# A change to a kernel

A Trainium2 kernel in raw Bass. Each change is traced through the code before it is run; then its result is given, and at the end why.

## The inputs

From the reference program:

~~~python
D_MODEL = 1024
BATCH = 1
SEQ = 256
DEPTH = 2
N_A_LAYERS = DEPTH // 2
N_B_LAYERS = DEPTH - N_A_LAYERS
D_FF = 2816
EPS = 1e-6
NEG = -1e30
M_HEADS = 8
M_DV = D_MODEL // M_HEADS
M_DQK = M_DV // 2
M_CHUNK = 64
N_QH = 16
N_KVH = 4
HEAD_DIM = 64
CMP_BLOCK = 32
CMP_STRIDE = 16
CMP_HIDDEN = 256
SEL_BLOCK = 64
SEL_TOPK = 16
WINDOW = 512
Q_BLOCK = 64
FORCE_SCORE = 1e4
N_MIXERS = 4
BLOCK_Q = 128
LN_EPS = 1e-5
RMS_EPS = 1e-6
DN_ALPHA = (2 * DEPTH) ** 0.25
DN_BETA = (8 * DEPTH) ** -0.25
ROPE_THETA = 500000.0
ROPE_FRACTION = 4
FOX_HEADS = 8
FOX_HEAD_DIM = D_MODEL // FOX_HEADS
DSA_HEADS = 8
DSA_HEAD_DIM = D_MODEL // DSA_HEADS
DSA_ROPE_DIM = DSA_HEAD_DIM // ROPE_FRACTION
DSA_NOPE_DIM = DSA_HEAD_DIM - DSA_ROPE_DIM
DSA_KV_RANK = 128
IDX_HEADS = 8
IDX_DIM = 64
IDX_ROPE_DIM = IDX_DIM // ROPE_FRACTION
TOPK_MAX = 256
RWKV_HEAD_DIM = 64
RWKV_HEADS = D_MODEL // RWKV_HEAD_DIM
RWKV_DECAY_LORA = 64
RWKV_AAA_LORA = 64
RWKV_GN_EPS = 64e-5
RET_HEADS = 4
def setup_inputs(seed=0):
    out = dict(first_inputs(seed))
    for name, value in second_inputs(seed + 1).items():
        if name != "x":
            out[name + "_2"] = value
    return out
def setup_inputs(seed=0):
    import zlib
    import numpy as np
    out = dict(_drawn_inputs(seed))
    spreads = {}
    factors = {'ffn_norm': 2.954,
     'a_g_head': 5.048,
     'kv_norm': 8.0,
     'cmp_pe': 8.0,
     'k_norm': 8.0,
     'b_q_norm': 8.0,
     'dsa_kv_norm_g_2': 8.0}
    for name, (base, spread) in spreads.items():
        noise = np.random.default_rng([zlib.crc32(name.encode()), seed]).standard_normal(out[name].shape)
        drawn = base * np.exp(spread * noise) if base else spread * noise
        out[name] = jnp.asarray(drawn.astype(out[name].dtype))
    for name, factor in factors.items():
        out[name] = (out[name] * factor).astype(out[name].dtype)
    return out
~~~

## The kernel

This version passes the check below. Parts that the changes do not touch are left out, as marked.

~~~python
from contextlib import ExitStack
import numpy as np
import concourse.bass as bass
from concourse import mybir
F32 = mybir.dt.float32
F32R = mybir.dt.float32r
U32 = mybir.dt.uint32
I32 = mybir.dt.int32
ALU = mybir.AluOpType
ACT = mybir.ActivationFunctionType
AX = mybir.AxisListType.X
P = 128
D = 1024
T = 256
KT = D // P
NT = T // P
# ... lines 17 to 19 left out
EPS = 1e-6
LN_EPS = 1e-5
ALPHA = (2 * 2) ** 0.25
BIG = 1e30
# ... lines 24 to 27 left out
QH, KVH, HD = 16, 4, 64
NCMP = 15
C_ID = 0
C_CAUS = 128
C_CMASK = C_CAUS + 256
C_CKEEP = C_CMASK + 64
# ... lines 34 to 71 left out
def program(nc, a, out):
    A_CHUNK, B_CHUNK = "A", "B"
    stages = {
        "mlstm": (a["a_w_in"][0], [(A_CHUNK, 2048, 272), (A_CHUNK, 2320, 384), (A_CHUNK, 2704, 384),
                                   (A_CHUNK, 1024, 512), (A_CHUNK, 1536, 512), (B_CHUNK, 0, 512), (B_CHUNK, 512, 512)]),
        "kv": (a["kv_w"], [(A_CHUNK, 0, 512), (A_CHUNK, 512, 512), (A_CHUNK, 1024, 512)]),
        "nsa": (a["b_w_in"][0], [(A_CHUNK, 0, 512), (A_CHUNK, 512, 512), (A_CHUNK, 1024, 48)]),
        "fox": (a["fox_w_in_2"], [(A_CHUNK, 2736, 344), (A_CHUNK, 2048, 344), (A_CHUNK, 2392, 344), (B_CHUNK, 3080, 512),
# ... lines 80 to 88 left out
    first_piece, first_chunk, pieces = {}, {}, []
    n_chunks = 0
    for name in order:
        first_piece[name] = len(pieces)
        first_chunk[name] = n_chunks
        if name.startswith("ffn"):
            pieces += [None] * (3 * NI + (4 if name == "ffn2" else 0))
        elif name in outs:
            pieces += out_pieces(outs[name])
        else:
# ... lines 99 to 105 stand in the diff
            return ctx.enter_context(nc.sbuf_tensor(name, shape, dt))
        def sem(name):
            return ctx.enter_context(nc.semaphore(name))
        PS = ctx.enter_context(nc.psum_tensor("PS", [P, 8, 512], F32))
# ... lines 110 to 114 left out
        XH = sb("XH", [P, KT, T], F32R)
        XL = sb("XL", [P, KT, T], F32R)
        xs_at = (nc.sbuf_base + 31) // 32 * 32
        xs = sb("xs", [P, NT, D])
        gh_at = (nc.sbuf_base + 31) // 32 * 32
        GH = sb("GH", [P, 2, T], F32R)
# ... lines 121 to 127 left out
        scr = sb("scr", [P, 1024])
        con = sb("con", [P, C_ALL])
        par = sb("par", [P, P])
        qgain = sb("qgain", [P, 1])
        w2s = sb("w2s", [P, 2, 2, HD])
        bif = sb("bif", [HEADS, 3])
        ss = sb("ss", [P, 32])
# ... lines 135 to 137 left out
        rr = sb("rr", [P, 32])
        lns = sb("lns", [P, 8])
        sn = sb("sn", [P, 2])
        rn = sb("rn", [P, 2])
        ri = sb("ri", [P, 2])
        r2 = sb("r2", [P, 2])
        nmin = sb("nmin", [P, 96])
        zsum = sb("zsum", [P, 96])
        rz = sb("rz", [P, 96])
        n_cm = sb("n_cm", [P, 3 * 32])
# ... lines 148 to 154 left out
        ident = con[:, C_ID:C_ID + P]
        caus = con[:, C_CAUS:C_CAUS + 256]
        zcol = con[:, C_CAUS:C_CAUS + 1]
        cmask = con[:, C_CMASK:C_CMASK + 64].rearrange("p (t n) -> p t n", t=NT)
        ckeep = con[:, C_CKEEP:C_CKEEP + 64].rearrange("p (t n) -> p t n", t=NT)
# ... lines 160 to 176 left out
        KTS, VTS, KB, VB, v_k, v_kd, v_cd, v_ct, v_sc, v_scT = carve(
            0, 2 * KVH * T, 2 * NT * T, KVH * 64, 2 * KVH * P, 1024, 2048, 2048, 2048, 256, 256)
        KTS = KTS.rearrange("p (b h t) -> p b h t", b=2, h=KVH)
        VTS = VTS.rearrange("p (b t d) -> p b t d", b=2, t=NT)
        KB = KB.rearrange("p (h n) -> p h n", h=KVH)
        VB = VB.rearrange("p (h k n) -> p h k n", h=KVH, k=2)
# ... lines 183 to 194 left out
        MIX = AW - 4096
        t_S, t_PT = carve(MIX, 2048, 2048)
        wide = t_S
# ... lines 198 to 206 left out
        t_S = t_S.rearrange("p (b j s) -> p b j s", b=2, j=4)
        t_PT = t_PT.rearrange("p (b s j t) -> p b s j t", b=2, s=2, j=4)
        n_qT, n_gt, n_cs, n_cpT = carve(keep, 2048, 96, 1024, 1024)
        n_qT = n_qT.rearrange("p (k t) -> p k t", k=KT)
        n_gt = n_gt.rearrange("p (t c) -> p t c", t=NT)
        n_cs = n_cs.rearrange("p (t h n) -> p t h n", t=NT, h=QH)
        n_cpT = n_cpT.rearrange("p (t g q) -> p t g q", t=NT, g=KVH)
# ... lines 214 to 240 left out
        lo_done = sem("lo_done")
        used = sem("used")
# ... lines 243 to 246 left out
        root_out = sem("root_out")
# ... lines 248 to 264 left out
        chunk_act = sem("chunk_act")
        chunk_dve = sem("chunk_dve")
# ... lines 267 to 270 left out
        by_act = sem("by_act")
# ... lines 272 to 278 left out
        s_ready = sem("s_ready")
        masked = sem("masked")
        expd = sem("expd")
        scaled = sem("scaled")
        pt_ps = sem("pt_ps")
        pt_act = sem("pt_act")
        pt_dve = sem("pt_dve")
        pv_done = sem("pv_done")
        z_raw = sem("z_raw")
        z_hi = sem("z_hi")
        z_ready = sem("z_ready")
        cs_ps = sem("cs_ps")
        cs_neg = sem("cs_neg")
# ... lines 292 to 297 stand in the diff
        ol_ready = sem("ol_ready")
# ... lines 299 to 305 stand in the diff
        gains = {"ffn0": R_FFN, "ffn1": R_FFN + 8, "ffn2": R_FFN + 16, "ffn3": R_FFN + 24, "mlstm": R_MIX,
                 "nsa": R_MIX + 8, "kv": R_KV, "mlstm_out": R_HEAD}
# ... lines 308 to 333 left out
        for_act_names = ["abs0", "block0", "block1", "abs1", "ln00", "ln01", "ln10", "ln11"]
        for_act_no = {name: k + 1 for k, name in enumerate(for_act_names)}
# ... lines 336 to 346 stand in the diff
        in_ffn2 = ("ct0", "ct1", "ct2", "ct3", "kt0", "kt1", "kt2", "kt3", "c0", "c0T", "kcmp", "kcmpT", "c1", "c1T", "vcmp")
# ... lines 348 to 351 left out
        def chunk_end(stage, c):
            return first_piece[stage] + sum(2 if n * KT > PIECE else 1 for _, _, n in stages[stage][1][:c + 1])
# ... lines 354 to 364 left out
            return 3 * i + 4 + inserted(f, i + 2) if i < NI - 1 else 3 * i + 2 + inserted(f, NI)
# ... lines 366 to 373 stand in the diff
            return c0 + skip - 2064, n - skip, skip
# ... lines 375 to 382 left out
        def place(j, w):
            return 512 * (j % 2) + w * (j // 2)
        index_parts = [(0, (0, 2, 4, 6)), (0, (1, 3, 5, 7)), (1, (0, 2)), (1, (4, 6)), (1, (1, 3)), (1, (5, 7))]
        def second_tiles(u):
            return sum(unit_t[:u + 1])
        O_ps = PS[:, 6:8, :].rearrange("p b (k t) -> p (b k) t", t=P)
# ... lines 389 to 485 left out
        def _(pe):
# ... lines 487 to 491 left out
            def product(o, terms, start, stop):
                for i, (xh, xl, wh, wl) in enumerate(terms):
                    mm(o, xl, wh, start=start and i == 0, stop=False, skip_group_check=True)
                    mm(o, xh, wl, start=False, stop=False, skip_group_check=True)
                for i, (xh, _, wh, _) in enumerate(reversed(terms)):
                    last = mm(o, xh, wh, start=False, stop=stop and i == len(terms) - 1, skip_group_check=True)
                return last
# ... lines 499 to 512 left out
            def first_products(o, name, t, banks, los=(0, 0)):
                for i, (w, ks) in enumerate(banks):
                    if los[i]:
                        pe.wait_ge(lo_done, los[i])
                    pe.wait_ge(turned_hi, 4 * turns.index(name) + 2 * t + w + 1)
                    for j, (k, wh, wl) in enumerate(ks):
                        xh = XH[:, k, t * P:t * P + P]
                        mm(o, xh, wl, start=i == 0 and j == 0, stop=False, skip_group_check=True)
                        mm(o, xh, wh, start=False, stop=False, skip_group_check=True)
            def last_products(o, name, t, w, ks, stop):
                for j, (k, wh, _) in enumerate(ks):
                    pe.wait_ge(x_ready, x_at(name, t, k))
                    last = mm(o, XL[:, k, t * P:t * P + P], wh, start=False, stop=stop and j == len(ks) - 1,
                              skip_group_check=True)
                return last
# ... lines 528 to 675 left out
            def parts_n(p, k, n):
                return (whi[:, p % SLOTS, 0:k * n].rearrange("p (k n) -> p k n", k=k),
                        wlo[:, p % SLOTS, 0:k * n].rearrange("p (k n) -> p k n", k=k))
# ... lines 679 to 705 left out
            def side(name):
# ... lines 707 to 709 left out
                    pe.wait_ge(side_act, looks(back, "act"))
# ... lines 711 to 756 stand in the diff
                    t, g = i // 2, i % 2
                    w = P * (t + 1)
                    if t:
                        pe.wait_ge(masked, 4 * (u0 + 2))
                        pe.wait_ge(chunk_dve, first_chunk[stage] + len(stages[stage][1]))
                    for j in range(4):
                        at = score_at(i, j)
                        last = scores(score_bank(i)[:, at:at + w], t, g, 0, j, w)
                    last.then_inc(s_ready, 1)
                def turn_p(i):
# ... lines 767 to 777 left out
                def value(i):
                    u, t, g = u0 + i, i // 2, i % 2
                    pe.wait_ge(pt_act, u + 1)
                    if t:
                        pe.wait_ge(pt_dve, second_tiles(u))
                    values(t, g, 0, t_PT[:, u % 2, :, :, :]).then_inc(pv_done, 1)
# ... lines 784 to 811 left out
                def values(t, g, b, PT):
                    for j in range(4):
                        for s in range(t + 1):
                            last = mm(O_ps[:, 4 * g + j, :], V(s, 4 * g + j), PT[:, s, j, :],
                                      start=s == 0, stop=s == t, skip_group_check=True)
                    return last
# ... lines 818 to 921 left out
            def compressing(i, t):
# ... lines 923 to 930 left out
                elif (i, t) == (6, 0):
                    o = side("kcmp")
                    for k in range(2):
                        last = mm(o[:, 0:HD], v_scT[:, k, :], w2s[:, 0, k, :], start=k == 0, stop=k == 1,
                                  skip_group_check=True)
                    last.then_inc(side_ps, 1)
                elif (i, t) == (7, 0):
                    o = side("kcmpT")
                    pe.wait_ge(side_src, src_no["kcmpT"])
                    tr(o[:, 0:P], v_kc, ident).then_inc(side_ps, 1)
# ... lines 941 to 944 left out
                elif (i, t) == (9, 0):
                    o = side("vcmp")
                    for g in range(KVH):
                        for k in range(2):
                            last = mm(o[:, g * HD:g * HD + HD], v_rep[:, k, g, :, :],
# ... lines 950 to 996 stand in the diff
            chunk("fox", 1)
            pe.wait_ge(chunk_act, first_chunk["fox"] + 1)
            pe.wait_ge(chunk_dve, first_chunk["fox"] + 1)
# ... lines 1000 to 1072 left out
            def index_products(i):
                t, heads = index_parts[i]
                o, w = side(f"idx{i}"), P * (t + 1)
                for j, hh in enumerate(heads):
                    half = slice(64 * (hh % 2), 64 * (hh % 2) + 64)
                    last = mm(o[:, j * w:j * w + w], d_qiT[half, hh // 2, t * P:t * P + P], d_kiT[half, 0:w],
                              start=True, stop=True, skip_group_check=True)
                last.then_inc(side_ps, 1)
# ... lines 1081 to 1087 stand in the diff
                for k in (2 * j, 2 * j + 1):
                    for t in range(NT):
                        last = tr(PS[:, q_bank[j], (k % 2) * T + t * P:(k % 2) * T + t * P + P],
                                  xs[:, t, k * P:k * P + P], ident)
                last.then_inc(q_ps, 1)
            for i in range(4, 6):
                index_products(i)
            pe.wait_ge(qT_act, 4)
            pe.wait_ge(qT_dve, 4)
# ... lines 1097 to 1117 left out
        def _(act):
# ... lines 1119 to 1121 left out
            def link(ins):
                steps[0] += 1
                ins.then_inc(act_step, 1)
                act.wait_ge(act_step, steps[0])
# ... lines 1126 to 1128 left out
            def split_to(p_end):
                for p in range(split[0], min(p_end, NP)):
                    hi(p, pieces[p][1] if pieces[p] else PIECE)
                split[0] = max(split[0], min(p_end, NP))
# ... lines 1133 to 1164 left out
                def exps(t, i):
                    if t == 0:
                        act.wait_ge(a_ready, n0 + i + 1)
                    else:
                        act.wait_ge(used, p0 + in_piece(f, i) + 2)
                    A(ffe[:, t, :], PS[:, 4 + t, 0:FC], ACT.Sigmoid, scale=rn[:, t:t + 1]).then_inc(exp_done, 1)
# ... lines 1171 to 1192 left out
            def even_bank(stage, c):
                split_to(min(chunk_end(stage, c) + AHEAD, first_piece["dsa_out"] + (4 if c == 5 else 1))
                         if stage == "dsa" else chunk_end(stage, c) + AHEAD)
                act.wait_ge(chunk_ps, first_chunk[stage] + c + 1)
                return bank_of(stage, c, 0)
            def side(name):
                act.wait_ge(side_ps, made(side_no[name]))
# ... lines 1200 to 1224 stand in the diff
                    c = 4 * u + j
                    act.wait_ge(masked, c + 1)
                    A(t_S[:, u % 2, j, 0:w], t_S[:, u % 2, j, 0:w], ACT.Exp, scale=-1.0, bias=nmin[:, c:c + 1],
                      accum_out=zsum[:, c:c + 1]).then_inc(expd, 1)
            def first_of_pt(stage, i):
                u = unit0[stage] + i
                act.wait_ge(pt_ps, u + 1)
                A(t_PT[:, u % 2, 0, :, :].rearrange("p j t -> p (j t)"), PS[:, 4 + i if i < 2 else 4, :], ACT.Copy)\
                    .then_inc(pt_act, 1)
            def z_parts(stage):
                def finish(t, _):
                    act.wait_ge(z_raw, 2 * (zstage[stage] - 1) + t + 1)
                    A(XH[:, :, t * P:t * P + P], z_mix, ACT.Copy).then_inc(z_hi, 1)
# ... lines 1238 to 1330 left out
            def compressing(i, t):
# ... lines 1332 to 1350 left out
                elif (i, t) == (8, 1):
                    o = side("c1T")
                    for k in range(2):
                        src = o[:, k * P:k * P + P].rearrange("p (g n) -> p g n", g=KVH)
                        last = A(v_rep[:, k, :, :, :], src.unsqueeze(2).to_broadcast([P, KVH, 4, 32]), ACT.Copy)
# ... lines 1356 to 1382 stand in the diff
            o = even_bank("fox", 0)
            A(f_f[:, 0, :], o[:, 336:344], ACT.Copy)
            A(f_v[:, 0, 688:1024], o[:, 0:336], ACT.Copy).then_inc(chunk_act, 1)
            o = even_bank("fox", 1)
            A(f_v[:, 0, 0:344], o[:, 0:344], ACT.Copy).then_inc(chunk_act, 1)
            def silu_sigmoid(stage, c, m):
                o = even_bank(stage, c)
                A(f_gate[:, m:m + 2, :], two(o), ACT.Sigmoid)
                act.wait_ge(used, chunk_end(stage, c))
# ... lines 1392 to 1488 left out
        def _(dve):
# ... lines 1490 to 1492 left out
            def link(ins):
                steps[0] += 1
                ins.then_inc(dve_step, 1)
                dve.wait_ge(dve_step, steps[0])
# ... lines 1497 to 1500 left out
            def split_to(p_end):
                for p in range(split[0], min(p_end, NP)):
                    lo(p, pieces[p][1] if pieces[p] else PIECE)
                split[0] = max(split[0], min(p_end, NP))
# ... lines 1505 to 1518 left out
            def mean_square(w, n, eps, of=ss):
                link(V.tensor_scalar(rv[:, 0:w], of[:, 0:w], 1.0 / n, eps, ALU.mult, ALU.add))
# ... lines 1521 to 1541 left out
            def two(x):
                return x.rearrange("p (m t) -> p m t", m=2)
# ... lines 1544 to 1607 left out
            def odd_bank(stage, c):
                split_to(chunk_end(stage, c) + AHEAD)
                dve.wait_ge(used, chunk_end(stage, c))
                return bank_of(stage, c, 1)
# ... lines 1612 to 1656 stand in the diff
                                           1.0, BIG * 4, ALU.add, ALU.min, nmin[:, 4 * u + j:4 * u + j + 1])\
                        .then_inc(masked, 1)
            def scale_four(stage, i):
                u, w = unit0[stage] + i, P * (i // 2 + 1)
                dve.wait_ge(expd, 4 * u + 4)
                link(V.reciprocal(rz[:, 4 * u:4 * u + 4], zsum[:, 4 * u:4 * u + 4]))
                for j in range(4):
                    V.tensor_scalar(t_S[:, u % 2, j, 0:w], t_S[:, u % 2, j, 0:w], rz[:, 4 * u + j:4 * u + j + 1],
                                    None, ALU.mult).then_inc(scaled, 1)
# ... lines 1666 to 1669 left out
            def low_of_z(stage, t, z):
                dve.wait_ge(z_hi, 2 * zstage[stage] + t + 1)
                V.tensor_tensor(XL[:, :, t * P:t * P + P], z, XH[:, :, t * P:t * P + P].bitcast(F32), ALU.subtract)\
                    .then_inc(z_ready, 1)
# ... lines 1674 to 1864 left out
            def compressing(i, t):
# ... lines 1866 to 1913 left out
                elif (i, t) == (9, 0):
                    o = side("vcmp")
                    for j in range(4):
                        q = slice(32 * j, 32 * j + 32)
                        last = V.tensor_copy(VB[q, :, j // 2, HD * (j % 2):HD * (j % 2) + HD],
# ... lines 1919 to 1971 stand in the diff
            o = odd_bank("fox", 0)
            V.tensor_copy(f_f[:, 1, :], o[:, 336:344])
            V.tensor_copy(f_v[:, 1, 688:1024], o[:, 0:336]).then_inc(chunk_dve, 1)
            o = odd_bank("fox", 1)
            V.tensor_copy(f_v[:, 1, 0:344], o[:, 0:344]).then_inc(chunk_dve, 1)
            def silu_gate(stage, c, m):
                if stage == "fox":
                    split_to(chunk_end(stage, c) + AHEAD)
                dve.wait_ge(chunk_act, first_chunk[stage] + c + 1)
# ... lines 1981 to 2091 left out
            V.tensor_copy(xs[:, 1, 512:1024], bank_of("dsa", 3, 1)).then_inc(chunk_dve, 1)
# ... lines 2093 to 2170 left out
def kernel(**inputs):
# ... lines 2172 to 2182 left out
    args["con"] = nc.dram_tensor("con_dram", arr.shape, F32, kind="ExternalInput").ap()
# ... lines 2184 to 2187 left out
~~~

## The check

Each version is built for the chip and then run in the instruction-level simulator with its race detector on. The run must end, and the outputs must be finite and agree with the reference within bounds. A version can fail by a data race, a semaphore race, a deadlock, NaN or inf, wrong values, a read of memory that it has not written, or a refusal by the build. The simulator fills memory that was never written with NaN and refuses most reads of bytes that still belong to an earlier tile.

## Change 1, to the kernel above

~~~diff
--- before.py
+++ after.py
@@ -99,7 +99,7 @@
             w, chunks = stages[name]
             for _, c0, n in chunks:
                 pieces += chunk_pieces(w, c0, n)
-            n_chunks += len(chunks)
+            n_chunks += 0 if name == "nsa" else len(chunks)
     NP = len(pieces)
     with ExitStack() as ctx:
         def sb(name, shape, dt=F32):
@@ -292,6 +292,17 @@
         cs_exp = sem("cs_exp")
         q_norm = sem("q_norm")
         q_ps = sem("q_ps")
+        n_ps = sem("n_ps")
+        n_in = sem("n_in")
+        n_const = sem("n_const")
+        n_score = sem("n_score")
+        n_least = sem("n_least")
+        n_exp = sem("n_exp")
+        n_scaled = sem("n_scaled")
+        n_turned = sem("n_turned")
+        n_pt_act = sem("n_pt_act")
+        n_pt_dve = sem("n_pt_dve")
+        n_sum = sem("n_sum")
         qT_act = sem("qT_act")
         qT_dve = sem("qT_dve")
         for_act = sem("for_act")
@@ -299,7 +310,7 @@
         uv_done = sem("uv_done")
         idx_acc = sem("idx_acc")
         out_sent = sem("out_sent")
-        roots = ["ffn0", "mlstm", "head", "ffn1", "kv", "keys", "kcmp", "nsa", "q", "ffn3", "ln00", "ln01", "ckv",
+        roots = ["ffn0", "mlstm", "head", "ffn1", "kv", "keys", "kcmp", "nsa", "q0", "q1", "ffn3", "ln00", "ln01", "ckv",
                  "ln10", "ln11"]
         norms = ["ffn0", "mlstm", "ffn1", "kv", "nsa", "ffn3"]
         turns = ["ffn0", "mlstm", "mlstm_out", "ffn1", "kv", "ffn2", "nsa", "ffn3", "fox", "dsa"]
@@ -336,11 +347,8 @@
         by_act_names = ["log0", "og", "fh0", "c0", "fh1", "c1", "gates", "log1", "ln00", "ln01", "ln10", "ln11"]
         by_act_no = {name: k + 1 for k, name in enumerate(by_act_names)}
         src_no = {name: k + 1 for k, name in enumerate(sources)}
-        unit0 = {"nsa": 0, "fox": 16, "dsa": 20}
-        units = {"nsa": [(t, g, b) for t in range(NT) for g in range(KVH) for b in range(2)],
-                 "fox": [(t, g, 0) for t in range(NT) for g in range(2)],
-                 "dsa": [(t, g, 0) for t in range(NT) for g in range(2)]}
-        unit_t = [t for st in ("nsa", "fox", "dsa") for t, _, _ in units[st]]
+        unit0 = {"fox": 0, "dsa": 4}
+        unit_t = [0, 0, 1, 1] * 2
         zstage = {"nsa": 0, "fox": 1, "dsa": 2}
         def looks(k, who):
             return sum(1 for _, w in sides[:k + 1] if w == who)
@@ -366,8 +374,25 @@
         def turn_bank(name, t, w):
             if name == "mlstm_out":
                 return 4 + 2 * t + w
-            return w if t and name != "dsa" else 6 + w
+            return w if t and name not in ("nsa", "dsa") else 6 + w
         q_bank = (0, 1, 4, 5)
+        n_units = [(0, g, None) for g in range(KVH)] + [(1, g, b) for g in range(KVH) for b in range(2)]
+        n_ident, n_later = GH[:, 0, 0:P], GH[:, 0, P:2 * P]
+        def n_bank(t, c):
+            return ((4, 5, 0), (1, 2, 3))[t][c]
+        def n_rows(k):
+            return (8, P) if k < KVH else (4, T)
+        def n_cols(k):
+            at = 8 * k if k < KVH else 4 * k + 4 * KVH
+            return slice(at, at + n_rows(k)[0])
+        def n_slot(k, b, j):
+            return 4 * (j % 2) + 2 * b + j // 2 if k < KVH else 2 * (j % 2) + j // 2
+        def n_score_banks(k):
+            n, w = n_rows(k)
+            return PS[:, 2 * (k % 2):2 * (k % 2) + 2, :].rearrange("p b n -> p (b n)").rearrange("p (j s) -> p j s", j=n)
+        def n_weights(k):
+            n, w = n_rows(k)
+            return wide[:, 1024 * (k % 2):1024 * (k % 2) + 1024].rearrange("p (j s) -> p j s", j=n)
         def og_part(c):
             _, c0, n = stages["mlstm"][1][c]
             skip = 16 if c0 == 2048 else 0
@@ -711,46 +736,6 @@
                 if back >= 0 and looks(back, "dve"):
                     pe.wait_ge(side_dve, looks(back, "dve"))
                 return side_bank(name)
-            def attend(stage, scores, values, finish=None):
-                todo, u0 = units[stage], unit0[stage]
-                def score(i):
-                    t, g, b = todo[i]
-                    u, w = u0 + i, P * (todo[i][0] + 1)
-                    if i >= 2:
-                        pe.wait_ge(masked, 4 * (u - 1))
-                    bank = PS[:, 2 * (u % 2):2 * (u % 2) + 2, :].rearrange("p b n -> p (b n)")
-                    for j in range(4):
-                        last = scores(bank[:, place(j, w):place(j, w) + w], t, g, b, j, w)
-                    last.then_inc(s_ready, 1)
-                def turn_p(i):
-                    u, t = u0 + i, todo[i][0]
-                    pe.wait_ge(scaled, 4 * (u + 1))
-                    if u:
-                        pe.wait_ge(pt_act, u)
-                    if second_tiles(u - 1) and u:
-                        pe.wait_ge(pt_dve, second_tiles(u - 1))
-                    for s in range(t + 1):
-                        for j in range(4):
-                            last = tr(PS[:, 4 + s, j * P:j * P + P], t_S[:, u % 2, j, s * P:s * P + P], ident)
-                    last.then_inc(pt_ps, 1)
-                def value(i):
-                    u, (t, g, b) = u0 + i, todo[i]
-                    pe.wait_ge(pt_act, u + 1)
-                    if t:
-                        pe.wait_ge(pt_dve, second_tiles(u))
-                    if i and todo[i - 1][0] != t:
-                        if finish:
-                            finish(0)
-                        pe.wait_ge(z_ready, 2 * zstage[stage] + 1)
-                    values(t, g, b, t_PT[:, u % 2, :, :, :]).then_inc(pv_done, 1)
-                score(0)
-                for i in range(len(todo)):
-                    if i + 1 < len(todo):
-                        score(i + 1)
-                    if i:
-                        value(i - 1)
-                    turn_p(i)
-                value(len(todo) - 1)
             def attend_four(stage, scores, values, fill, uv=None):
                 u0, name = unit0[stage], f"{stage}_out"
                 def score(i):
@@ -950,47 +935,141 @@
                                       w2s[:, 1, k, :], start=k == 0, stop=k == 1, skip_group_check=True)
                     last.then_inc(side_ps, 1)
             ffn(2, compressing)
-            for c in range(3):
-                chunk("nsa", c)
-            pe.wait_ge(q_norm, 1)
-            for j in range(4):
-                for k in (2 * j, 2 * j + 1):
-                    for t in range(NT):
-                        last = tr(PS[:, 4 + j, (k % 2) * T + t * P:(k % 2) * T + t * P + P],
-                                  xs[:, t, k * P:k * P + P], ident)
+            def n_chunk(t, c):
+                n, end = stages["nsa"][1][c][2], chunk_end("nsa", c)
+                o = PS[:, n_bank(t, c), 0:n]
+                if t == 0:
+                    pe.wait_ge(lo_done, end)
+                if c == 0:
+                    banks = []
+                    for w in range(2):
+                        wh, wl = parts_n(end - 2 + w, 4, n)
+                        banks.append((w, [(4 * w + k, wh[:, k, :], wl[:, k, :]) for k in range(4)]))
+                    first_products(o, "nsa", t, banks)
+                    for w, ks in banks:
+                        last = last_products(o, "nsa", t, w, ks, w == 1)
+                        if t == 1:
+                            last.then_inc(used, 1)
+                else:
+                    ps = [(end - 2, 4), (end - 1, 4)] if c == 1 else [(end - 1, 8)]
+                    for i, (p, kn) in enumerate(ps):
+                        wh, wl = parts_n(p, kn, n)
+                        last = product(o, [(XH[:, kn * i + k, t * P:t * P + P], XL[:, kn * i + k, t * P:t * P + P],
+                                            wh[:, k, :], wl[:, k, :]) for k in range(kn)],
+                                       start=i == 0, stop=i == len(ps) - 1)
+                        if t == 1:
+                            last.then_inc(used, 1)
+                if t == 0:
+                    last.then_inc(n_ps, 1)
+            def q_turned(t, half, bank):
+                for k in range(4):
+                    kk = 4 * half + k
+                    last = tr(PS[:, bank, k * P:k * P + P], xs[:, t, kk * P:kk * P + P], ident)
                 last.then_inc(q_ps, 1)
-            pe.wait_ge(qT_act, 2)
-            pe.wait_ge(qT_dve, 2)
-            for t in range(NT):
+            def cmp_scores(t, bank):
                 for k in range(KT):
-                    last = mm(PS[:, t, 64 * k:64 * k + 64], n_qT[:, k, t * P:t * P + P], KB[:, k // 2, :],
+                    last = mm(PS[:, bank, 64 * k:64 * k + 64], n_qT[:, k, t * P:t * P + P], KB[:, k // 2, :],
                               start=True, stop=True, skip_group_check=True)
                 last.then_inc(cs_ps, 1)
-            def turn_cmp():
-                pe.wait_ge(cs_neg, 2)
-                for t in range(NT):
-                    for g in range(KVH):
-                        last = tr(PS[:, 4 + t, g * P:g * P + P], n_cs[:, t, 4 * g:4 * g + 4, :], ident)
-                    last.then_inc(cs_ps, 1)
-                pe.wait_ge(cs_exp, 2)
-                pe.wait_ge(cs_neg, 3)
-            turn_cmp()
-            def n_scores(o, t, g, b, j, w):
-                half = slice(64 * (j % 2), 64 * (j % 2) + 64)
-                return mm(o, n_qT[half, 2 * g + j // 2, t * P:t * P + P], KTS[half, b, g, 0:w], start=True, stop=True,
-                          skip_group_check=True)
-            def n_values(t, g, b, PT):
-                if b == 0:
+            def cmp_turned(t, bank):
+                pe.wait_ge(cs_neg, 2 * t + 2)
+                for g in range(KVH):
+                    last = tr(PS[:, bank, g * P:g * P + P], n_cs[:, t, 4 * g:4 * g + 4, :], ident)
+                last.then_inc(cs_ps, 1)
+            def cmp_values(t):
+                pe.wait_ge(cs_exp, 2 * t + 2)
+                for g in range(KVH):
                     for jj in range(2):
-                        mm(O_ps[:, 2 * g + jj, :], VB[:, g, jj, :], n_cpT[:, t, g, :], start=jj == 0, stop=False,
+                        last = mm(O_ps[:, 2 * g + jj, :], VB[:, g, jj, :], n_cpT[:, t, g, :], start=False,
+                                  stop=True, skip_group_check=True)
+                last.then_inc(n_sum, 1)
+            def n_scores(k):
+                t, g, one = n_units[k]
+                if k == 0:
+                    pe.wait_ge(n_const, 1)
+                    pe.wait_ge(n_in, 4)
+                elif k == 1:
+                    pe.wait_ge(n_in, 6)
+                else:
+                    pe.wait_ge(n_exp, k - 1)
+                if k == KVH:
+                    pe.wait_ge(qT_act, 2)
+                    pe.wait_ge(qT_dve, 2)
+                o, (n, w) = n_score_banks(k), n_rows(k)
+                for m in range(2):
+                    mm(o[:, n // 2 * m:n // 2 * m + n // 2, P * t:P * t + P], n_ident,
+                       n_later.unsqueeze(1).to_broadcast([P, n // 2, P]), start=True, stop=False, skip_group_check=True)
+                for b in range(2) if one is None else (one,):
+                    for j in range(4):
+                        half = slice(64 * (j % 2), 64 * (j % 2) + 64)
+                        last = mm(o[:, n_slot(k, b, j), :], n_qT[half, 2 * g + j // 2, t * P:t * P + P],
+                                  KTS[half, b, g, 0:w], start=False, stop=True, skip_group_check=True)
+                last.then_inc(n_score, 1)
+            def n_turn(k):
+                t, _, one = n_units[k]
+                pe.wait_ge(n_scaled, k + 1)
+                if k:
+                    pe.wait_ge(n_pt_act, k)
+                    pe.wait_ge(n_pt_dve, k)
+                for x in range(2):
+                    for j in range(4):
+                        p_ = n_weights(k)[:, n_slot(k, x, j), :] if one is None else                             n_weights(k)[:, n_slot(k, one, j), x * P:x * P + P]
+                        last = tr(PS[:, 4 + x, j * P:j * P + P], p_, ident)
+                last.then_inc(n_turned, 1)
+            def n_values(k):
+                t, g, one = n_units[k]
+                pe.wait_ge(n_pt_act, k + 1)
+                pe.wait_ge(n_pt_dve, k + 1)
+                if k == KVH:
+                    pe.wait_ge(z_ready, 1)
+                for x in range(2):
+                    b, s = (x, 0) if one is None else (one, x)
+                    for par_ in range(2):
+                        mm(O_ps[64 * par_:64 * par_ + 64, 2 * g:2 * g + 2, :], VTS[:, b, s, HD * g:HD * g + HD],
+                           t_PT[:, k % 2, x, par_:4:2, :], start=g % 2 == 0 and b == 0 and x == 0, stop=False,
                            skip_group_check=True)
-                for s in range(t + 1):
-                    for par_ in range(2):
-                        last = mm(O_ps[64 * par_:64 * par_ + 64, 2 * g:2 * g + 2, :],
-                                  VTS[:, b, s, HD * g:HD * g + HD], PT[:, s, par_:4:2, :], start=False,
-                                  stop=b == 1 and s == t, skip_group_check=True)
-                return last
-            attend("nsa", n_scores, n_values)
+            n_chunk(0, 0)
+            for w in range(2):
+                turn_h("nsa", 1, w)
+            n_chunk(0, 1)
+            n_chunk(0, 2)
+            n_chunk(1, 0)
+            pe.wait_ge(q_norm, 1)
+            for half in range(2):
+                q_turned(0, half, 6 + half)
+            n_chunk(1, 1)
+            pe.wait_ge(qT_act, 1)
+            pe.wait_ge(qT_dve, 1)
+            cmp_scores(0, 4)
+            n_chunk(1, 2)
+            n_scores(0)
+            n_scores(1)
+            pe.wait_ge(q_norm, 2)
+            for half in range(2):
+                q_turned(1, half, 6 + half)
+            for k in range(len(n_units)):
+                if k + 2 < len(n_units):
+                    n_scores(k + 2)
+                if k == 0:
+                    pe.wait_ge(cs_neg, 1)
+                n_turn(k)
+                if k:
+                    n_values(k - 1)
+                if k == 0:
+                    pe.wait_ge(qT_act, 2)
+                    pe.wait_ge(qT_dve, 2)
+                    cmp_scores(1, 7)
+                elif k == 2:
+                    pe.wait_ge(cs_neg, 3)
+                    cmp_turned(0, 7)
+                    pe.wait_ge(cs_exp, 2)
+                elif k == KVH:
+                    cmp_values(0)
+                elif k == len(n_units) - 2:
+                    pe.wait_ge(n_exp, k + 1)
+                    cmp_turned(1, 2 * (k % 2))
+            n_values(len(n_units) - 1)
+            cmp_values(1)
             out_stage("nsa_out")
             ffn(3)
             chunk("fox", 0)
@@ -1081,7 +1160,7 @@
             for i in range(4):
                 index_products(i)
             chunk("dsa", 4)
-            pe.wait_ge(q_norm, 2)
+            pe.wait_ge(q_norm, 3)
             pe.wait_ge(chunk_act, first_chunk["dsa"] + 4)
             pe.wait_ge(chunk_dve, first_chunk["dsa"] + 4)
             for j in range(4):
@@ -1200,25 +1279,6 @@
                 return side_bank(name)
             def two(x):
                 return x.rearrange("p (m t) -> p m t", m=2)
-            def attend(stage, finish):
-                todo, u0 = units[stage], unit0[stage]
-                def exps(i):
-                    u, w = u0 + i, P * (todo[i][0] + 1)
-                    for j in range(4):
-                        c = 4 * u + j
-                        act.wait_ge(masked, c + 1)
-                        A(t_S[:, u % 2, j, 0:w], t_S[:, u % 2, j, 0:w], ACT.Exp, scale=-1.0, bias=nmin[:, c:c + 1],
-                          accum_out=zsum[:, c:c + 1]).then_inc(expd, 1)
-                exps(0)
-                for i in range(len(todo)):
-                    if i + 1 < len(todo):
-                        exps(i + 1)
-                    act.wait_ge(pt_ps, u0 + i + 1)
-                    A(t_PT[:, (u0 + i) % 2, 0, :, :].rearrange("p j t -> p (j t)"), PS[:, 4, :], ACT.Copy)\
-                        .then_inc(pt_act, 1)
-                    if i and todo[i - 1][0] != todo[i][0]:
-                        finish(0, u0 + i)
-                finish(1, u0 + len(todo))
             def exps_four(stage, i):
                 u, w = unit0[stage] + i, P * (i // 2 + 1)
                 for j in range(4):
@@ -1356,27 +1416,83 @@
                     last.then_inc(side_act, 1)
             ffn(2, compressing)
             turn("nsa")
+            A(n_ident, ident, ACT.Copy)
+            A(n_later, caus[:, P:2 * P], ACT.Copy).then_inc(n_const, 1)
             root_of("nsa")
-            for c in (0, 1):
-                o = even_bank("nsa", c)
-                A(xs[:, 0, 512 * c:512 * c + 512], o, ACT.Identity, scale=rn[:, 0:1]).then_inc(chunk_act, 1)
-            o = even_bank("nsa", 2)
-            A(n_gt[:, 0, :], o[:, 0:48], ACT.Identity, scale=rn[:, 0:1]).then_inc(chunk_act, 1)
-            act.wait_ge(chunk_act, first_chunk["nsa"] + 3)
-            act.wait_ge(chunk_dve, first_chunk["nsa"] + 3)
+            first = first_piece["nsa"]
+            def n_landed(t, c):
+                if t == 0:
+                    act.wait_ge(n_ps, c + 1)
+                else:
+                    act.wait_ge(used, chunk_end("nsa", c))
+                return PS[:, n_bank(t, c), :]
+            def q_in(t, c):
+                o, cols = n_landed(t, c), slice(512 * c, 512 * c + 512)
+                A(xs[:, t, cols], o, ACT.Identity, scale=rn[:, t:t + 1])
+                if t:
+                    act.wait_ge(root_out, roots.index("q0") + 1)
+                A(scr[:, cols], o, ACT.Square, scale=rn[:, t:t + 1]).then_inc(n_in, 1)
+            def gates_in(t):
+                o = n_landed(t, 2)
+                A(n_gt[:, t, :], o[:, 0:48], ACT.Identity, scale=rn[:, t:t + 1]).then_inc(n_in, 1)
+            def q_gained(t, bank):
+                A(n_qT[:, 0:4, t * P:t * P + P], PS[:, bank, :].rearrange("p (k t) -> p k t", k=4), ACT.Identity,
+                  scale=qgain[:, 0:1]).then_inc(qT_act, 1)
+            def cmp_exp(t):
+                act.wait_ge(cs_neg, 2 * t + 1)
+                A(n_cs[:, t, :, :], n_cs[:, t, :, :], ACT.Exp, scale=-1.0).then_inc(cs_exp, 1)
+            def cmp_out(t, bank):
+                act.wait_ge(cs_ps, 2 * t + 2)
+                A(n_cpT[:, t, :, :].rearrange("p g q -> p (g q)"), PS[:, bank, :], ACT.Copy).then_inc(cs_exp, 1)
+            def n_exps(k):
+                if k >= 2:
+                    act.wait_ge(n_turned, k - 1)
+                act.wait_ge(n_least, k + 1)
+                o, c = n_score_banks(k), n_cols(k).start
+                for j in range(n_rows(k)[0]):
+                    last = A(n_weights(k)[:, j, :], o[:, j, :], ACT.Exp, scale=-1.0, bias=nmin[:, c + j:c + j + 1],
+                             accum_out=zsum[:, c + j:c + j + 1])
+                last.then_inc(n_exp, 1)
+            def n_first_of_pt(k):
+                act.wait_ge(n_turned, k + 1)
+                A(t_PT[:, k % 2, 0, :, :].rearrange("p j t -> p (j t)"), PS[:, 4, :], ACT.Copy).then_inc(n_pt_act, 1)
+            def n_z(t):
+                act.wait_ge(n_sum, t + 1)
+                A(XH[:, :, t * P:t * P + P], O_ps, ACT.Copy).then_inc(z_hi, 1)
+            q_in(0, 0)
+            q_in(0, 1)
+            split_to(first + 5)
+            gates_in(0)
+            split_to(first + 7)
+            q_in(1, 0)
+            act.wait_ge(q_ps, 1)
+            q_gained(0, 6)
+            q_in(1, 1)
+            gates_in(1)
+            act.wait_ge(n_in, 6)
             A(n_gt, n_gt, ACT.Sigmoid).then_inc(by_act, 1)
-            for j in (0, 2):
-                act.wait_ge(q_ps, j + 1)
-                A(n_qT[:, 2 * j:2 * j + 2, :], two(PS[:, 4 + j, :]), ACT.Identity, scale=qgain[:, 0:1])\
-                    .then_inc(qT_act, 1)
-            act.wait_ge(cs_neg, 1)
-            A(n_cs, n_cs, ACT.Exp, scale=-1.0).then_inc(cs_exp, 1)
-            act.wait_ge(cs_ps, 3)
-            A(n_cpT[:, 0, :, :].rearrange("p g q -> p (g q)"), PS[:, 4, :], ACT.Copy).then_inc(cs_exp, 1)
-            def n_finish(t, u):
-                act.wait_ge(pv_done, u)
-                A(XH[:, :, t * P:t * P + P], O_ps, ACT.Copy).then_inc(z_hi, 1)
-            attend("nsa", n_finish)
+            n_exps(0)
+            act.wait_ge(q_ps, 3)
+            q_gained(1, 6)
+            n_exps(1)
+            cmp_exp(0)
+            for k in range(len(n_units)):
+                n_first_of_pt(k)
+                if k == KVH:
+                    n_z(0)
+                if k + 2 < len(n_units):
+                    n_exps(k + 2)
+                if k == 1:
+                    cmp_exp(1)
+                elif k == 2:
+                    cmp_out(0, 7)
+                elif k == KVH + 2:
+                    split_to(first + 8)
+                elif k == KVH + 4:
+                    split_to(first + 9)
+                elif k == len(n_units) - 2:
+                    cmp_out(1, 2 * (k % 2))
+            n_z(1)
             turn("ffn3", "nsa_out")
             ffn(3)
             turn("fox")
@@ -1612,45 +1728,11 @@
             def side(name):
                 dve.wait_ge(side_ps, made(side_no[name]))
                 return side_bank(name)
-            def attend(stage, masks, finish, gate=None):
-                todo, u0 = units[stage], unit0[stage]
-                def mask(i):
-                    (t, g, b), u = todo[i], u0 + i
-                    w = P * (t + 1)
-                    dve.wait_ge(s_ready, u + 1)
-                    if u >= 2:
-                        dve.wait_ge(pt_ps, u - 1)
-                    bank = PS[:, 2 * (u % 2):2 * (u % 2) + 2, :].rearrange("p b n -> p (b n)")
-                    for j in range(4):
-                        V.tensor_tensor_reduce(t_S[:, u % 2, j, 0:w], bank[:, place(j, w):place(j, w) + w], masks(t, g, j), 1.0, BIG * 4,
-                                               ALU.add, ALU.min, nmin[:, 4 * u + j:4 * u + j + 1]).then_inc(masked, 1)
-                def scale(i):
-                    (t, g, b), u = todo[i], u0 + i
-                    w = P * (t + 1)
-                    r = rz[:, 4 * u:4 * u + 4]
-                    dve.wait_ge(expd, 4 * u + 4)
-                    link(V.reciprocal(r, zsum[:, 4 * u:4 * u + 4]))
-                    if gate:
-                        link(V.tensor_tensor(r, r, gate(t, g, b), ALU.mult))
-                    for j in range(4):
-                        V.tensor_scalar(t_S[:, u % 2, j, 0:w], t_S[:, u % 2, j, 0:w], rz[:, 4 * u + j:4 * u + j + 1],
-                                        None, ALU.mult).then_inc(scaled, 1)
-                mask(0)
-                for i in range(len(todo)):
-                    if i + 1 < len(todo):
-                        mask(i + 1)
-                    scale(i)
-                    if todo[i][0]:
-                        dve.wait_ge(pt_ps, u0 + i + 1)
-                        V.tensor_copy(t_PT[:, (u0 + i) % 2, 1, :, :].rearrange("p j t -> p (j t)"), PS[:, 5, :])\
-                            .then_inc(pt_dve, 1)
-                    if i and todo[i - 1][0] != todo[i][0]:
-                        finish(0, u0 + i)
-                finish(1, u0 + len(todo))
             def mask_four(stage, i, mask):
                 u, w = unit0[stage] + i, P * (i // 2 + 1)
                 dve.wait_ge(s_ready, u + 1)
-                dve.wait_ge(pt_ps, u - 1)
+                if u >= 2:
+                    dve.wait_ge(pt_ps, u - 1)
                 for j in range(4):
                     at = score_at(i, j)
                     V.tensor_tensor_reduce(t_S[:, u % 2, j, 0:w], score_bank(i)[:, at:at + w], mask(i // 2, i % 2, j),
@@ -1919,53 +2001,84 @@
                                              o[q, 0:256].rearrange("p (h d) -> p h d", h=KVH))
                     last.then_inc(side_dve, 1)
             ffn(2, compressing)
-            for c in (0, 1):
-                o = odd_bank("nsa", c)
-                V.tensor_scalar(xs[:, 1, 512 * c:512 * c + 512], o, rn[:, 1:2], None, ALU.mult).then_inc(chunk_dve, 1)
-            dve.wait_ge(chunk_act, first_chunk["nsa"] + 2)
-            dve.wait_ge(chunk_dve, first_chunk["nsa"] + 2)
-            xs32 = xs[:, :, :].rearrange("p t (h d) -> p (t h) d", d=HD)
-            sq32 = wide.rearrange("p (h d) -> p h d", d=HD)
-            link(V.tensor_tensor(sq32, xs32, xs32, ALU.mult))
-            link(V.tensor_reduce(ss[:, 0:32], sq32, AX, ALU.add))
-            o = odd_bank("nsa", 2)
-            V.tensor_scalar(n_gt[:, 1, :], o[:, 0:48], rn[:, 1:2], None, ALU.mult).then_inc(chunk_dve, 1)
-            mean_square(32, HD, EPS)
-            root("q", 32)
-            V.tensor_tensor(xs32, xs32, rr[:, 0:32].unsqueeze(2).to_broadcast([P, 32, HD]), ALU.mult)\
-                .then_inc(q_norm, 1)
-            dve.wait_ge(by_act, by_act_no["gates"])
-            for j in (1, 3):
-                dve.wait_ge(q_ps, j + 1)
-                V.tensor_scalar(n_qT[:, 2 * j:2 * j + 2, :], two(PS[:, 4 + j, :]), qgain[:, 0:1], None, ALU.mult)\
-                    .then_inc(qT_dve, 1)
-            cm_min, cm_sum = n_cm[:, 0:32], n_cm[:, 32:64]
-            cs32 = n_cs.rearrange("p t h n -> p (t h) n")
-            dve.wait_ge(cs_ps, 2)
-            for t in range(NT):
-                last = V.tensor_tensor(n_cs[:, t, :, :], PS[:, t, :].rearrange("p (h n) -> p h n", h=QH),
-                                       cmask[:, t:t + 1, :].to_broadcast([P, QH, 32]), ALU.add)
-            link(last)
-            link(V.tensor_reduce(cm_min, cs32, AX, ALU.min))
-            V.tensor_tensor(cs32, cs32, cm_min.unsqueeze(2).to_broadcast([P, 32, 32]), ALU.subtract)\
-                .then_inc(cs_neg, 1)
-            dve.wait_ge(cs_exp, 1)
-            for t in range(NT):
-                last = V.tensor_tensor(n_cs[:, t, :, :], n_cs[:, t, :, :],
-                                       ckeep[:, t:t + 1, :].to_broadcast([P, QH, 32]), ALU.mult)
-            link(last)
-            link(V.tensor_reduce(cm_sum, cs32, AX, ALU.add))
-            link(V.tensor_scalar(cm_sum, cm_sum, 1e-30, None, ALU.max))
-            link(V.reciprocal(cm_sum, cm_sum))
-            link(V.tensor_tensor(cm_sum.rearrange("p (t h) -> p t h", t=NT), cm_sum.rearrange("p (t h) -> p t h", t=NT),
-                                 n_gt[:, :, 0:QH], ALU.mult))
-            V.tensor_tensor(cs32, cs32, cm_sum.unsqueeze(2).to_broadcast([P, 32, 32]), ALU.mult).then_inc(cs_neg, 1)
-            dve.wait_ge(cs_ps, 4)
-            V.tensor_copy(n_cpT[:, 1, :, :].rearrange("p g q -> p (g q)"), PS[:, 5, :]).then_inc(cs_neg, 1)
-            def n_finish(t, u):
-                low_of_z("nsa", t, O_ps)
-            attend("nsa", lambda t, g, j: caus[:, P * (1 - t):2 * P], n_finish,
-                   lambda t, g, b: n_gt[:, t, QH * (b + 1) + 4 * g:QH * (b + 1) + 4 * g + 4])
+            first = first_piece["nsa"]
+            cm_min, cm_sum = n_cm[:, 0:QH], n_cm[:, 32:32 + QH]
+            def q_root(t):
+                dve.wait_ge(n_in, 3 * t + 2)
+                link(V.tensor_reduce(ss[:, 0:QH], scr[:, :].rearrange("p (h d) -> p h d", d=HD), AX, ALU.add))
+                mean_square(QH, HD, EPS)
+                root(f"q{t}", QH)
+            def q_normed(t):
+                q = xs[:, t, :].rearrange("p (h d) -> p h d", d=HD)
+                V.tensor_tensor(q, q, rr[:, 0:QH].unsqueeze(2).to_broadcast([P, QH, HD]), ALU.mult).then_inc(q_norm, 1)
+            def q_gained(t, bank):
+                dve.wait_ge(q_ps, 2 * t + 2)
+                V.tensor_scalar(n_qT[:, 4:8, t * P:t * P + P], PS[:, bank, :].rearrange("p (k t) -> p k t", k=4),
+                                qgain[:, 0:1], None, ALU.mult).then_inc(qT_dve, 1)
+            def cmp_least(t, bank):
+                dve.wait_ge(cs_ps, 2 * t + 1)
+                s = n_cs[:, t, :, :]
+                link(V.tensor_tensor(s, PS[:, bank, :].rearrange("p (h n) -> p h n", h=QH),
+                                     cmask[:, t:t + 1, :].to_broadcast([P, QH, 32]), ALU.add))
+                link(V.tensor_reduce(cm_min, s, AX, ALU.min))
+                V.tensor_tensor(s, s, cm_min.unsqueeze(2).to_broadcast([P, QH, 32]), ALU.subtract).then_inc(cs_neg, 1)
+            def cmp_shares(t):
+                dve.wait_ge(cs_exp, 2 * t + 1)
+                s = n_cs[:, t, :, :]
+                link(V.tensor_reduce(cm_sum, s, AX, ALU.add))
+                link(V.reciprocal(cm_sum, cm_sum))
+                dve.wait_ge(by_act, by_act_no["gates"])
+                link(V.scalar_tensor_tensor(out=cm_sum, in0=cm_sum, scalar=ckeep[:, t, 0:1], in1=n_gt[:, t, 0:QH],
+                                            op0=ALU.mult, op1=ALU.mult))
+                V.tensor_tensor(s, s, cm_sum.unsqueeze(2).to_broadcast([P, QH, 32]), ALU.mult).then_inc(cs_neg, 1)
+            def n_least_of(k):
+                dve.wait_ge(n_score, k + 1)
+                V.tensor_reduce(nmin[:, n_cols(k)], n_score_banks(k), AX, ALU.min).then_inc(n_least, 1)
+            def n_scale(k):
+                t, g, one = n_units[k]
+                r, (n, w) = rz[:, n_cols(k)], n_rows(k)
+                gates = n_gt[:, t, QH:3 * QH].rearrange("p (b g i j) -> p j b g i", b=2, g=KVH, i=2)
+                dve.wait_ge(n_exp, k + 1)
+                link(V.reciprocal(r, zsum[:, n_cols(k)]))
+                if one is None:
+                    link(V.tensor_tensor(r.rearrange("p (j b i) -> p j b i", j=2, b=2),
+                                         r.rearrange("p (j b i) -> p j b i", j=2, b=2), gates[:, :, :, g, :], ALU.mult))
+                else:
+                    link(V.tensor_tensor(r.rearrange("p (j i) -> p j i", j=2), r.rearrange("p (j i) -> p j i", j=2),
+                                         gates[:, :, one, g, :], ALU.mult))
+                V.tensor_tensor(n_weights(k), n_weights(k), r.unsqueeze(2).to_broadcast([P, n, w]), ALU.mult)                    .then_inc(n_scaled, 1)
+            def n_second_of_pt(k):
+                dve.wait_ge(n_turned, k + 1)
+                V.tensor_copy(t_PT[:, k % 2, 1, :, :].rearrange("p j t -> p (j t)"), PS[:, 5, :]).then_inc(n_pt_dve, 1)
+            split_to(first + 5)
+            q_root(0)
+            q_normed(0)
+            q_gained(0, 7)
+            split_to(first + 7)
+            q_root(1)
+            q_normed(1)
+            n_least_of(0)
+            n_least_of(1)
+            q_gained(1, 7)
+            cmp_least(0, 4)
+            for k in range(len(n_units)):
+                n_scale(k)
+                if k + 2 < len(n_units):
+                    n_least_of(k + 2)
+                if k == KVH + 1:
+                    low_of_z("nsa", 0, O_ps)
+                n_second_of_pt(k)
+                if k == 0:
+                    cmp_shares(0)
+                elif k == 1:
+                    cmp_least(1, 7)
+                elif k == 3:
+                    cmp_shares(1)
+                elif k == KVH + 2:
+                    split_to(first + 8)
+                elif k == KVH + 4:
+                    split_to(first + 9)
+            low_of_z("nsa", 1, O_ps)
             split_to(piece_end("nsa_out") + AHEAD - 1)
             update_and_turn("nsa_out", 1.0)
             ffn(3)
~~~

### Trace

1. Hunks in diff order.
- `n_chunks += 0 if name == "nsa"`: `first_chunk` of later stages drops by 3 (`chunk_act`, `chunk_dve`, `chunk_ps` counts).
- Eleven new semaphores, `n_ps` to `n_sum`.
- `roots`: "q" becomes "q0", "q1".
- `unit0 = {"fox": 0, "dsa": 4}`, `unit_t` of 8 entries; `units` is gone.
- `turn_bank`: "nsa" turns into banks 6 and 7. New `n_units` (12), `n_ident`/`n_later` in GH, `n_bank`, `n_slot`, `n_score_banks` (banks 0–3), `n_weights` (`wide`).
- PE: `attend` removed; per-tile `n_chunk`, `q_turned`, `cmp_scores`, `cmp_turned`, `cmp_values`, `n_scores`, `n_turn`, `n_values`, and a new schedule. It touches `cs_ps`, `cs_neg`, `cs_exp`, `q_ps` and banks 0–7.
- PE dsa: `q_norm` wait 2 becomes 3.
- ACT: `attend` removed; new nsa body.
- DVE: `attend` removed; `mask_four` waits on `pt_ps` only for `u >= 2`; new nsa body.

2. Chunk counters. The new nsa body increments neither `chunk_act` nor `chunk_dve`; its landings use `n_ps`, `used` and `n_in`. Three chunks removed from `n_chunks` match three removed increments per engine. Closed.

3. Units. fox starts at 0 and dsa at 4, four units each; `unit_t = [0, 0, 1, 1] * 2` has eight entries. At u = 0, `pt_ps, u - 1` would be -1, hence the guard. `nmin` columns for nsa: 4 units of 8, then 8 of 4, `n_cols(11)` = 60..63, inside 96. Closed.

4. `q_norm`: nsa now increments it twice (`q_normed(0)`, `q_normed(1)`), so dsa's third is 3. Closed.

5. Projection banks. t = 0 uses 4, 5, 0 and t = 1 uses 1, 2, 3: six distinct banks. `n_scores(0)` writes banks 0 and 1; `n_in` order is q(0,0), q(0,1), gates 0, q(1,0), q(1,1), gates 1. Waiting for 4 covers gates 0 (bank 0) and q(1,0) (bank 1). `n_scores(1)` writes 2 and 3 after `n_in` 6. `cmp_scores(0, 4)` writes bank 4 after `q_norm` 1, which follows `n_in` 2, so q(0,0) has been read. Closed.

6. Is `scr` overwritten early? `q_in(1, c)` waits for `root_out` of "q0", which follows the DVE reduction of `scr` through `q_root(0)`. The engine that serves the roots is in left-out lines. The order of the waits is right.

7. Start-up progress. ACT q(0,0), q(0,1) → DVE `q_root(0)`, `q_normed(0)` → PE `q_turned(0, ...)`, `q_ps` 1 and 2 → ACT `q_gained(0, 6)`, DVE `q_gained(0, 7)` → PE `cmp_scores(0, 4)`, making `cs_ps` 1. `n_scores(0)`, `n_scores(1)` and `q_turned(1)` (after `q_norm` 2) follow. DVE `q_root(1)` needs `n_in` 5, which ACT delivers after `q_gained(0, 6)`. No circle here.

8. PSUM start flags. In `n_scores` each half's mask product starts its own bank; the other columns then find clear bits and are overwritten, as the Trainium skill's PSUM page describes for a product without `first_mm`. In `n_values` g = 0 starts bank 6 and g = 2 starts bank 7, per 64-partition half; g = 1 and 3 overwrite onto clear bits. Closed.

9. The compressed-branch counters, with real values. Increments of `cs_ps` on PE: `cmp_scores(0, 4)` gives 1; at k = 0 `cmp_scores(1, 7)` gives 2; at k = 2 `cmp_turned(0, 7)` gives 3; at k = 10 `cmp_turned(1, ...)` gives 4. The actual order is scores 0, scores 1, turned 0, turned 1. The base is 0: the removed code waited for absolute 2, 3 and 4, with four increments of its own.

10. Who waits? DVE `cmp_least(t, bank)` has `dve.wait_ge(cs_ps, 2 * t + 1)`: t = 0 needs 1, t = 1 needs 3. That formula fits scores 0, turned 0, scores 1, which is not the order in step 9. At DVE k = 1, `cmp_least(1, 7)` thus needs 3, which is the increment of `cmp_turned(0, 7)`.

11. Can PE reach `cmp_turned(0, 7)`? At k = 2 PE issues `n_scores(4)` (needs `n_exp` 3, available), then `n_turn(2)`, which has `pe.wait_ge(n_scaled, k + 1)`, that is 3. The third `n_scaled` comes from DVE `n_scale(2)`, at the top of DVE's k = 2, behind the stalled `cmp_least(1, 7)`. Even past that, PE has `pe.wait_ge(cs_neg, 3)`. `cs_neg` counts: `cmp_least(0)` 1, `cmp_shares(0)` 2, `cmp_least(1)` 3. The third is the stalled instruction itself. The circle is closed: DVE waits for `cs_ps` 3, PE for `n_scaled` 3.

12. Does another increment reach 3? The printed increments of `cs_ps` are only those four, and fox comes after nsa. ACT is stalled as well: at k = 1 `cmp_exp(1)` waits for `cs_neg` 3.

13. Does DVE really reach that wait? k = 0: `n_scale(0)` (`n_exp` 1), `n_least_of(2)` (`n_score` 3, PE after `n_exp` 1), `n_second_of_pt(0)` (`n_turned` 1), `cmp_shares(0)` (`cs_exp` 1 from `cmp_exp(0)`). k = 1: `n_scale(1)`, `n_least_of(3)`, `n_second_of_pt(1)` (`n_turned` 2, PE needs `n_scaled` 2 and the first `n_pt_act` and `n_pt_dve`). All are met, so the stall is reached on every schedule.

14. `cs_exp` has the same mismatch: `cmp_exp(0)` 1, `cmp_exp(1)` 2, `cmp_out(0)` 3. PE's `pe.wait_ge(cs_exp, 2)` before bank 7 is reused would be met by `cmp_exp(1)`, and `cmp_out(0)` waits for `cs_ps` 2, already met by `cmp_scores(1)`. Those would race on bank 7, but ACT never gets past `cmp_exp(1)`, so they are not met.

15. Operands: the DVE instructions read one PSUM tensor each, PE writes PSUM only, ACT writes SBUF. The new F32R copies go to GH, declared F32R. No refusal shows.

16. Ranking: the circle over `cs_ps` 3, `n_scaled` 3 and `cs_neg` 3 is certain on every schedule. The bank 7 races lie behind it. The forecast is a hang in the nsa stage, with DVE in `cmp_least(1, 7)`, PE in `n_turn(2)` and ACT in `cmp_exp(1)`.

Verdict before the run: it deadlocks (chance of passing: 3 in 100).

### Result

The version deadlocked.

~~~text
DeadlockException: Deadlock detected!
simulate(): machine quiescent with 19 timeline(s) still parked — deadlock:
  core 0 I-10808: parked on SemWait { wait: SyncWait { sync_type: semaphore, id: 166, ant_name: Some("cs_ps"), wait_mode: sem_ge_imm, wait_value: Some(3), wait_reg: None }, receive_overhead_ns: 7 }
  core 0 I-472: parked on SemWait { wait: SyncWait { sync_type: semaphore, id: 118, ant_name: Some("used"), wait_mode: sem_ge_imm, wait_value: Some(133), wait_reg: None }, receive_overhead_ns: 0 }
  core 0 I-4974: parked on SemWait { wait: SyncWait { sync_type: semaphore, id: 177, ant_name: Some("n_scaled"), wait_mode: sem_ge_imm, wait_value: Some(3), wait_reg: None }, receive_overhead_ns: 12 }
[cut]
~~~

## Trying a fix

Steps 10 and 11 found this: the parked `cs_ps` 3 is `cmp_least(1, 7)`, the parked `n_scaled` 3 is `n_turn(2)`. Waits must follow the real order: both scores before both turns on `cs_ps`, and step 14's order on `cs_exp`. The message is cut.

~~~diff
--- before.py
+++ after.py
@@ -978,5 +978,5 @@
                 last.then_inc(cs_ps, 1)
             def cmp_values(t):
-                pe.wait_ge(cs_exp, 2 * t + 2)
+                pe.wait_ge(cs_exp, t + 3)
                 for g in range(KVH):
                     for jj in range(2):
@@ -1063,5 +1063,5 @@
                     pe.wait_ge(cs_neg, 3)
                     cmp_turned(0, 7)
-                    pe.wait_ge(cs_exp, 2)
+                    pe.wait_ge(cs_exp, 3)
                 elif k == KVH:
                     cmp_values(0)
@@ -1443,5 +1443,5 @@
                 A(n_cs[:, t, :, :], n_cs[:, t, :, :], ACT.Exp, scale=-1.0).then_inc(cs_exp, 1)
             def cmp_out(t, bank):
-                act.wait_ge(cs_ps, 2 * t + 2)
+                act.wait_ge(cs_ps, t + 3)
                 A(n_cpT[:, t, :, :].rearrange("p g q -> p (g q)"), PS[:, bank, :], ACT.Copy).then_inc(cs_exp, 1)
             def n_exps(k):
@@ -2017,5 +2017,5 @@
                                 qgain[:, 0:1], None, ALU.mult).then_inc(qT_dve, 1)
             def cmp_least(t, bank):
-                dve.wait_ge(cs_ps, 2 * t + 1)
+                dve.wait_ge(cs_ps, t + 1)
                 s = n_cs[:, t, :, :]
                 link(V.tensor_tensor(s, PS[:, bank, :].rearrange("p (h n) -> p h n", h=QH),
@@ -2024,5 +2024,5 @@
                 V.tensor_tensor(s, s, cm_min.unsqueeze(2).to_broadcast([P, QH, 32]), ALU.subtract).then_inc(cs_neg, 1)
             def cmp_shares(t):
-                dve.wait_ge(cs_exp, 2 * t + 1)
+                dve.wait_ge(cs_exp, t + 1)
                 s = n_cs[:, t, :, :]
                 link(V.tensor_reduce(cm_sum, s, AX, ALU.add))
~~~

`cmp_least(1, 7)` now needs only `cmp_scores(1, 7)`, so `cs_neg` reaches 3 and all three engines go on. `cmp_out(0, 7)` waits for its own transposes, and `n_values(2)` cannot start bank 7 before that copy, since `cs_exp` must be 3. ACT reaches that copy after `n_exps(4)`, whose waits are met before PE stalls. The remaining risk is a race or wrong values in the later units or in fox and dsa, which have not yet run; a pass is likely. Chance of passing: 77 in 100.

The patched version passed the check.

The run confirms that the nsa stage gets past the circle and that the whole kernel agrees with the reference; the patched version was not run on a chip. The patch cures the fault and keeps the whole change. Its `cs_exp` 3 stands at `k == 2`, though bank 7 needs it only before `n_values(2)`, so `n_scores(5)` and `n_turn(3)` are held too. No hunk was tested alone.

## Why change 1 failed

Where the compute instructions of one engine raise a semaphore, a wait for a count names an increment only by its place in the order in which that engine runs them; the rule comes from the code. Before the change, both tiles passed each compressed stage up to the transposes together, under absolute counts written for that order. A chip would hang too: the Trainium skill's page on debugging hangs names unsatisfiable semaphore waits as a cause.

The trace in hindsight. Steps 9 to 11 decided it, and they hold: the running order of the `cs_ps` increments against `2 * t + 1`, then the path through `n_scaled`.

Step 14's second fault stands in the code but was never reached by the failing version; the patched version waits for `cs_exp` 3 and, in `cmp_out(0, 7)`, for `cs_ps` 3. The wait in `cmp_shares(1)` was no part of the circle: its old count would have been met by `cmp_out(0, 7)`, later than the `cmp_exp(1)` that it needs. Step 6 rested on left-out lines for the engine that serves the roots, and step 13 leans on that start-up. Stalls in DVE k = 1 and PE k = 2 show that the start-up went through.

To carry over. When one semaphore counts several stages of two interleaved tiles, list its increments in the order the issuing engine's loop runs them, then check each wait formula against that list. A formula that counts tile by tile can ask for an increment that lies behind the wait itself, or be met by one that comes before the increment it needs.
